# A change to a kernel

A Trainium2 kernel in raw Bass. Each change is traced through the code before it is run; then its result is given, and at the end why.

## The inputs

From the reference program:

~~~python
D_MODEL = 1024
BATCH = 1
SEQ = 256
DEPTH = 2
GRID_W = 64
CTX_LEN = 256
EPS = 1e-6
CONV_DIM = 512
CONV_WIDTH = 31
MLSTM_HEADS = 4
MLSTM_QK = 64
MLSTM_V = 128
MLSTM_CHUNK = 64
AB_SIZES = (CONV_DIM, CONV_DIM, MLSTM_HEADS * MLSTM_QK, MLSTM_HEADS * MLSTM_QK,
            MLSTM_HEADS * MLSTM_V, MLSTM_HEADS * MLSTM_V, 4 * MLSTM_HEADS)
AB_IN = sum(AB_SIZES)
AB_OUT = CONV_DIM + MLSTM_HEADS * MLSTM_V
MLA_HEADS = 16
MLA_Q_LORA = 512
MLA_KV_LORA = 256
MLA_NOPE = 64
MLA_ROPE = 32
MLA_V = 64
MLA_QK = MLA_NOPE + MLA_ROPE
MLA_IN = MLA_Q_LORA + MLA_KV_LORA + MLA_ROPE
ROPE_BASE = 10000.0
ATTN_BLOCK = 128
FFN_DIM = 2816
FFN_CONV_WIDTH = 3
HEAD_DIM = 64
ROPE_THETA = 10000.0
SWA_HEADS = 16
SWA_KV_HEADS = 4
SWA_WINDOW = 128
SWA_BLOCK = 128
SWA_Q = SWA_HEADS * HEAD_DIM
SWA_KV = SWA_KV_HEADS * HEAD_DIM
SWA_IN = SWA_Q + 2 * SWA_KV
NSA_HEADS = 16
NSA_KV_HEADS = 4
CMP_LEN = 32
CMP_STRIDE = 16
CMP_HIDDEN = 256
SEL_BLOCK = 64
SEL_TOPN = 16
NSA_WINDOW = 512
def setup_inputs(seed=0):
    out = dict(first_inputs(seed))
    for name, value in second_inputs(seed + 1).items():
        if name != "x":
            out[name + "_2"] = value
    return out
def setup_inputs(seed=0):
    import zlib
    import numpy as np
    out = dict(_drawn_inputs(seed))
    spreads = {}
    factors = {'ab_conv_b': 6.993,
     'ab_ln_b': 8.0,
     'ab_head_gain': 3.324,
     'mla_q_norm': 7.595,
     'mla_kv_norm': 4.507,
     'mla_q_gain': 8.0,
     'mla_k_gain': 8.0,
     'ffn_conv_b': 6.928,
     'a_sinks_2': 22.32,
     'b_cmp_pos_k_2': 8.0,
     'b_cmp_pos_v_2': 3.825,
     'b_cmp_k_w1_2': 4.328,
     'b_cmp_k_w2_2': 3.83}
    for name, (base, spread) in spreads.items():
        noise = np.random.default_rng([zlib.crc32(name.encode()), seed]).standard_normal(out[name].shape)
        drawn = base * np.exp(spread * noise) if base else spread * noise
        out[name] = jnp.asarray(drawn.astype(out[name].dtype))
    for name, factor in factors.items():
        out[name] = (out[name] * factor).astype(out[name].dtype)
    return out
~~~

## The kernel

This version passes the check below. Parts that the changes do not touch are left out, as marked.

~~~python
import math
import numpy as np
import concourse.bass as bass
from concourse import mybir
from concourse.alu_op_type import AluOpType as ALU
F32 = mybir.dt.float32
BF16 = mybir.dt.bfloat16
U32 = mybir.dt.uint32
ACT = mybir.ActivationFunctionType
AX = mybir.AxisListType
P = 128
D = 1024
KD = D // P
T = 256
TT = T // P
NTOK = 2 * T
CONV, TAPS = 512, 31
PAD = (TAPS - 1) // 2
HEADS_M, QK_M, V_M = 4, 64, 128
H_MLA, NOPE, ROPE, V_MLA = 16, 64, 32, 64
QK_MLA = NOPE + ROPE
QL, KVL = 512, 256
FFN = 2816
FC = FFN // P
H2, HD, KV2 = 16, 64, 4
G2 = H2 // KV2
# ... lines 27 to 32 stand in the diff
ALPHA = (2 * 2) ** 0.25
NEG = -1e30
NS = 7
SLOT = 2048
UNIT = KD * P
DUNIT = 256
UPS = SLOT // UNIT
DPS = SLOT // DUNIT
DQ = D // DUNIT
PLAN = [
    ("ada0", 24), ("ab", 11), ("ada1", 24), ("ab_out", 4),
    ("ffn0_up", FC), ("ffn0_down", FC * DQ // DPS),
    ("mla_in", 3), ("mla_uq", 3), ("mla_ukv", 2), ("mla_out", 4),
    ("ffn1_up", FC), ("ffn1_down", FC * DQ // DPS),
# ... lines 47 to 51 left out
BASE = {}
NSLOT = 0
for _name, _count in PLAN:
    BASE[_name] = NSLOT
    NSLOT += _count
TABLE = [
    ("c", 16), ("ada_b", 96), ("conv_w", 4 * TAPS), ("conv_b", 4), ("ln_g", 4), ("ln_b", 4),
    ("head_gain", 4), ("gate_b", 1), ("q_norm", 4), ("kv_norm", 2), ("q_gain", QK_MLA),
    ("k_gain", QK_MLA), ("ffn_cw", 2 * FC * 3), ("ffn_cb", 2 * FC), ("kr_w", KD * ROPE),
    ("ng_w", KD * 48), ("w2k", 2 * P), ("w2v", 2 * HD), ("router", KD * NEXP), ("sinks", H2),
    ("pos_k", LP), ("pos_v", LP), ("ln2_g", 4 * KD), ("ln2_b", 4 * KD),
    ("ident", P), ("over1024", P), ("over512", P), ("over256", P),
# ... lines 64 to 70 stand in the diff
for _name, _count in TABLE:
    COL[_name] = (NTAB, _count)
    NTAB += _count
ARENA = 24600
def program(nc, stream, table, x_in, out, upto=None):
    ctx_sems = {}
    def sem(name):
# ... lines 78 to 80 left out
    ring = nc.alloc_sbuf_tensor("ring", [P, NS, SLOT], F32)
    x = nc.alloc_sbuf_tensor("x", [P, KD, NTOK], F32)
    h = nc.alloc_sbuf_tensor("h", [P, KD, NTOK], F32)
# ... lines 84 to 90 left out
    arena = nc.alloc_sbuf_tensor("arena", [P, ARENA], F32)
    ps = nc.alloc_psum_tensor("ps", [P, 8, 512], F32)
    def col(name):
        a, n = COL[name]
        return tab[:, a:a + n]
    def carve(*sizes):
        at, found = 0, []
        for n in sizes:
            found.append(arena[:, at:at + n])
            at += n
        assert at <= ARENA, at
        return found
    ident = col("ident")
    table_ready, x_ready = sem("table_ready"), sem("x_ready")
    masks_ready, slot_read, out_stored = sem("masks_ready"), sem("slot_read"), sem("out_stored")
    weights_ready = [sem(f"weights_ready_{s}") for s in range(NS)]
    class Steps:
        def __init__(self, eng, name):
            self.eng, self.sem, self.n = eng, sem(name), 0
        def add(self, ins):
            ins.then_inc(self.sem, 1)
            self.n += 1
            return self.n
        def settle(self, n=None):
            self.eng.wait_ge(self.sem, self.n if n is None else n)
    class Slots:
        def __init__(self, pe):
            self.pe, self.n = pe, 0
        def take(self):
            s = self.n % NS
            self.pe.wait_ge(weights_ready[s], 16 * (self.n // NS + 1))
# ... lines 122 to 136 left out
    def slots_read(eng, stage, n):
        eng.wait_ge(slot_read, BASE[stage] + n)
    def units(slot):
        return slot.rearrange("p (u k c) -> p u k c", u=UPS, k=KD)
    stages = []
    def start():
        def scalar(act):
            act.eng.wait_ge(table_ready, 16)
            nc.scalar.activation(silu_c[:, :, :], col("c").rearrange("p (k s) -> p k s", k=KD),
                                 ACT.Silu).then_inc(sem("silu_c_ready"), 1)
# ... lines 147 to 154 left out
        return dict(name="start", scalar=scalar, vector=vector, tensor=tensor)
    def ada_products(pe, layer, first, count):
# ... lines 157 to 160 left out
        for s in range(first, first + count):
# ... lines 162 to 167 left out
            mm.then_inc(slot_read, 1)
# ... lines 169 to 177 left out
        return dict(name="ada0", tensor=lambda pe: ada_products(pe, 0, 0, 24),
                    vector=lambda dve: ada_vectors(dve, 0))
    def modulate(name, layer, c0, shift, after):
        W = NTOK - c0
# ... lines 182 to 186 left out
        def scalar(act):
# ... lines 188 to 192 left out
            nc.scalar.activation(std, ps[:, 6, 0:W], ACT.Sqrt, bias=col("eps6")).then_inc(G["std"], 1)
# ... lines 194 to 204 left out
                mm = nc.tensor.matmul(ps[:, 6, 0:W], col("over1024"), sq[:, k, :],
                                      start=(k == 0), stop=(k == KD - 1))
# ... lines 207 to 215 left out
        return dict(name=name, tensor=tensor, scalar=scalar, vector=vector)
    def h_block_ready(pe, name, c0, k):
        signals[name].wait(pe.eng, "h", (k + 1) * (2 if c0 == 0 else 1))
    def mixer0():
        UW = T + 2 * PAD
        (u0, u, qk, v1, sig_o, gi, lfs, cum, rows, mx, neg, zero, gcol, ecol, dg, dec, hs, tmp) = carve(
            4 * 2 * UW, 4 * NTOK, 4 * NTOK, 4 * HEADS_M * (V_M + 1), 4 * NTOK, NTOK, NTOK, NTOK, NTOK,
            NTOK, NTOK, NTOK, 4 * P, 32, 4 * P, 2 * 4 * NTOK // 2 * 1, 4 * NTOK, 4 * NTOK)
# ... lines 224 to 234 left out
        sg = tmp.rearrange("p (b t) -> p b t", b=4)
        sm = col("m_mask").rearrange("p (d t) -> p d t", d=2)
# ... lines 237 to 244 left out
        def tensor(pe):
            eng = pe.eng
            for b in range(4):
# ... lines 248 to 256 left out
                mm.then_inc(slot_read, 1)
# ... lines 258 to 260 left out
            mm.then_inc(slot_read, 1)
            for s, banks in enumerate([(5, 6), (0, 1)]):
# ... lines 263 to 269 left out
                mm.then_inc(slot_read, 1)
            eng.wait_ge(sem("conv_in_ready"), 4)
            eng.wait_ge(sem("m_qk_ready"), 2)
            for s in range(2):
# ... lines 274 to 278 left out
                mm.then_inc(slot_read, 1)
# ... lines 280 to 282 left out
            for s, banks in enumerate([(0, 1), (4, 2)]):
# ... lines 284 to 288 left out
                mm.then_inc(slot_read, 1)
# ... lines 290 to 338 left out
        def scalar(act):
# ... lines 340 to 357 left out
            for t, bank in enumerate((2, 3, 5, 6)):
                nc.scalar.activation(v1[:, t, :, 0:V_M], ps[:, bank, :].rearrange("p (h v) -> p h v", h=HEADS_M),
                                     ACT.Copy).then_inc(sem("m_v_ready"), 1)
# ... lines 361 to 367 left out
            for d in range(2):
                ins = nc.scalar.activation(ecol[:, :, d, :], gcol[:, :, 32 + 64 * d:32 + 64 * d + HEADS_M], ACT.Exp)
            ins.then_inc(sem("m_ecol_ready"), 1)
            for i in range(2 * HEADS_M):
# ... lines 372 to 380 left out
                for j in range(4):
                    ins = nc.scalar.activation(dec[:, j, j * P:(j + 1) * P], dg[:, j, :], ACT.Exp,
                                               bias=gcol[:, j, 64 * d + hd:64 * d + hd + 1])
                ins.then_inc(sem("m_decay_ready"), 1)
            for b in range(4):
                eng.wait_ge(sem("conv_centred"), b + 1)
                nc.scalar.activation(sg[:, b, :], u[:, b, :], ACT.Square).then_inc(sem("conv_square_ready"), 1)
            eng.wait_ge(sem("conv_var_done"), 1)
            nc.scalar.activation(gi, ps[:, 4, :], ACT.Sqrt, bias=col("eps6")).then_inc(sem("conv_std_ready"), 1)
# ... lines 390 to 396 left out
        def gpsimd(pool):
# ... lines 398 to 401 left out
            nc.gpsimd.memset(zero, 0.0).then_inc(sem("m_borders_ready"), 1)
        def vector(dve):
# ... lines 404 to 458 left out
            for i in range(2 * HEADS_M):
# ... lines 460 to 468 left out
                for j in range(4):
                    for a, b in spans[d][j]:
                        ins = nc.vector.tensor_tensor(dec[:, j, a * P:b * P], dec[:, j, a * P:b * P],
                                                      ps[:, j, a * P:b * P], ALU.mult)
                ins.then_inc(sem("m_weights_ready"), 1)
# ... lines 474 to 523 left out
        return dict(name=name, tensor=tensor, scalar=scalar, vector=vector, gpsimd=gpsimd)
    def out_proj(name, plan, c0, ready, layer=None, gate=None, src=None):
        G = Signals("residual", name, x=KD)
        W = NTOK - c0
# ... lines 528 to 541 left out
        return dict(name=name, tensor=tensor, vector=vector)
    def residual(m, y, c0, layer, gate, signal):
# ... lines 544 to 548 left out
        for t0, s in segs:
            ins = nc.vector.scalar_tensor_tensor(x[:, m, t0:t0 + T], y[:, t0 - c0:t0 - c0 + T],
# ... lines 551 to 553 left out
    def ffn(name, nblk, c0, conv, layer, gate, h_ready, src):
        W = NTOK - c0
        nseg = W // T
        G = Signals("ffn", name, hidden=nblk, conv=nblk if conv else 0, act=nblk)
        R = Signals("residual", name, x=KD)
        hid, t1, t2 = carve(nblk * W, 2 * W, 2 * W)
        hid = hid.rearrange("p (f t) -> p f t", f=nblk)
        t1 = t1.rearrange("p (b t) -> p b t", b=2)
        t2 = t2.rearrange("p (b t) -> p b t", b=2)
# ... lines 563 to 624 left out
        return dict(name=name, tensor=tensor, scalar=scalar, vector=vector)
    def attention(name, n_it, scores, segments, factors, values, exp_scale, before):
# ... lines 627 to 663 left out
        def scalar(act):
            for step in range(n_it + 2):
                if step < n_it:
# ... lines 667 to 671 left out
                    for n, (bank, c0, w, pc) in enumerate(segs):
                        ins = nc.scalar.activation(p[:, it % 2, pc:pc + w], ps[:, bank, c0:c0 + w], ACT.Exp,
# ... lines 674 to 677 left out
                        if name == "swa":
                            ins = nc.scalar.activation(st[:, it % 2, 12:13], col("sinks")[:, it // TT:it // TT + 1],
# ... lines 680 to 688 left out
        def vector(dve):
            for step in range(n_it + 2):
                if step >= 2:
# ... lines 692 to 698 left out
                    ins = nc.vector.tensor_copy(pt[:, b, 0:len(full), :],
                                                ps[:, 4 + b, 0:len(full) * P].rearrange("p (j t) -> p j t", t=P))
                    for j, (c, n, _) in enumerate(vs):
                        if n != P:
                            srcp = ps[0:n, 4 + b, j * P:(j + 1) * P] if j < 4 else ps[0:n, 2 + b, P:2 * P]
                            ins = nc.vector.tensor_copy(pt[0:n, b, j, :], srcp)
# ... lines 705 to 728 left out
                if 1 <= step <= n_it:
# ... lines 730 to 739 left out
                    for n, (bank, c0, w, pc) in enumerate(segs):
                        ins = nc.vector.tensor_scalar(p[:, b, pc:pc + w], p[:, b, pc:pc + w], st[:, b, 16 + n:17 + n],
                                                      None, ALU.mult)
                    ins.then_inc(G["probs"], 1)
        return dict(name=name, tensor=tensor, scalar=scalar, vector=vector)
    KT0, QT0, V0 = 0, H_MLA * NTOK, H_MLA * NTOK + H_MLA * T
    ATT_BASE = V0 + 4 * H_MLA * V_MLA
    def mla_proj():
# ... lines 748 to 768 left out
        S = lambda s: sem(f"mla_{s}")
# ... lines 770 to 835 left out
        def scalar(act):
# ... lines 837 to 846 left out
            nc.scalar.activation(stk, ps[:, 7, :], ACT.Sqrt, bias=col("eps6")).then_inc(S("stk"), 1)
            eng.wait_ge(S("msq"), 1)
            nc.scalar.activation(stq, ps[:, 6, 0:T], ACT.Sqrt, bias=col("eps6")).then_inc(S("stq"), 1)
# ... lines 850 to 854 left out
            for n, (kind, t) in enumerate(tiles):
# ... lines 856 to 861 left out
                else:
# ... lines 863 to 867 left out
                    nc.scalar.activation(tile[:, :, NOPE:QK_MLA], kr[:, t:t + 1, :].to_broadcast([P, H_MLA, ROPE]),
                                         ACT.Copy).then_inc(S("tile"), 1)
# ... lines 870 to 883 left out
        def turned_out(eng, unit, n, c):
# ... lines 885 to 888 left out
            if unit is nc.scalar:
                if 4 * n + c:
                    eng.wait_ge(S("turned"), 4 * n + c)
                nc.scalar.activation(dst, src, ACT.Copy).then_inc(S("turned"), 1)
# ... lines 893 to 895 left out
        def vector(dve):
# ... lines 897 to 902 left out
            for b in range(2):
                nc.vector.scalar_tensor_tensor(ckn[:, b, :], ps[:, 4 + b, :], col("kv_norm")[:, b:b + 1], rk,
                                               ALU.mult, ALU.mult).then_inc(S("ckn"), 1)
# ... lines 906 to 908 left out
            for b in range(4):
                nc.vector.scalar_tensor_tensor(cqn[:, b, :], ps[:, b, 0:T], col("q_norm")[:, b:b + 1], rq,
                                               ALU.mult, ALU.mult).then_inc(S("cqn"), 1)
            c1 = col("cos1").rearrange("p (t o c) -> p t o c", t=TT, o=1)
            s1 = col("sin1").rearrange("p (t o c) -> p t o c", t=TT, o=1)
            for n, (kind, t) in enumerate(tiles):
# ... lines 915 to 921 left out
                nc.vector.tensor_reduce(st[:, 0:16], sq[:, :, :], AX.X, ALU.add).then_inc(S("ss"), 1)
# ... lines 923 to 931 left out
                ins = nc.vector.tensor_tensor(tile[:, :, :], tile[:, :, :], gain.to_broadcast([P, H_MLA, QK_MLA]),
                                              ALU.mult)
                if not rotate:
                    ins.then_inc(S("rotated"), 1)
# ... lines 936 to 950 left out
        return dict(name=name, tensor=tensor, scalar=scalar, vector=vector)
# ... lines 952 to 963 left out
    def layer_norm(name, after, which):
# ... lines 965 to 971 left out
                mm = nc.tensor.matmul(ps[:, 0, 0:T], col("over1024"), x[:, k, T:NTOK], start=(k == 0), stop=(k == KD - 1))
# ... lines 973 to 975 left out
                mm = nc.tensor.matmul(ps[:, 1, 0:T], col("over1024"), sq[:, k, :], start=(k == 0), stop=(k == KD - 1))
            mm.then_inc(G["var"], 1)
        def vector(dve):
# ... lines 979 to 987 left out
            for k in range(KD):
                nc.vector.tensor_tensor(cen[:, k, :], cen[:, k, :], rstd, ALU.mult).then_inc(G["scaled"], 1)
        def scalar(act):
# ... lines 991 to 994 left out
            nc.scalar.activation(std, ps[:, 1, 0:T], ACT.Sqrt, bias=col("eps5")).then_inc(G["std"], 1)
# ... lines 996 to 1001 left out
        return dict(name=name, tensor=tensor, scalar=scalar, vector=vector)
    def swa():
        name = "swa_in"
        q, k, v, qr, kr, t1 = carve(KD * T, 2 * T, TT * T, KD * T, KV2 * T, 4 * T)
# ... lines 1006 to 1010 left out
        t1 = t1.rearrange("p (n t) -> p n t", n=4)
        S = lambda s: sem(f"swa_{s}")
# ... lines 1013 to 1015 left out
        def tensor(pe):
            for s in range(5):
# ... lines 1018 to 1026 left out
                mm.then_inc(slot_read, 1)
# ... lines 1028 to 1033 left out
            mm.then_inc(slot_read, 1)
            rotate_tensor(pe, name, jobs, lambda n: pe.eng.wait_ge(S("copied"), 10), (4, 5, 6, 7))
        def scalar(act):
            for b in range(10):
                slots_read(act.eng, "swa_in", b // 2 + 1)
                dst = q[:, b, :] if b < 8 else k[:, b - 8, :]
                nc.scalar.activation(dst, ps[:, b % 8, 0:T], ACT.Copy).then_inc(S("copied"), 1)
            slots_read(act.eng, "swa_in", 6)
            for t in range(TT):
                nc.scalar.activation(v[:, t, :], ps[:, 2 + t, 0:T], ACT.Copy).then_inc(S("v"), 1)
        def vector(dve):
            rotate_vector(dve, name, jobs, t1, (4, 5, 6, 7))
        def scores(it):
            head, i = it // TT, it % TT
            half = slice(64 * (head % 2), 64 * (head % 2) + 64)
            W = (i + 1) * P
# ... lines 1050 to 1054 left out
        def before(eng):
# ... lines 1056 to 1063 left out
        return dict(name=name, tensor=tensor, scalar=scalar, vector=vector), att
# ... lines 1065 to 1076 left out
    def rotate_vector(dve, name, jobs, t1, banks):
        for n, (src, plain, rot, dst) in enumerate(jobs):
            a = banks[2 * (n % 2)]
            dve.eng.wait_ge(sem(f"{name}_turn"), n + 1)
            signal = sem(f"{name}_rotated")
            if rot is None:
                pieces = [(slice(0, P), 0, T, dst)] if not isinstance(dst, list) else dst
                for part, c0, c1, d in pieces:
                    ins = nc.vector.tensor_copy(d, ps[part, a, c0:c1])
                ins.then_inc(signal, 1)
# ... lines 1087 to 1092 left out
            for part, c0, c1, d in pieces:
                ins = nc.vector.tensor_tensor(d, u[part, c0:c1], w[part, c0:c1], ALU.add)
            ins.then_inc(signal, 1)
    def nsa():
        name = "nsa_in"
        q, kk_, v, gates, ksr, kwr, t1, cmpk, cmpv, blk, hidc, vcc, kcc = carve(
# ... lines 1099 to 1106 left out
        t1 = t1.rearrange("p (n t) -> p n t", n=4)
# ... lines 1108 to 1113 left out
        S = lambda s: sem(f"nsa_{s}")
# ... lines 1115 to 1127 left out
        def tensor(pe):
            eng = pe.eng
            for s in range(8):
# ... lines 1131 to 1139 left out
                mm.then_inc(slot_read, 1)
            eng.wait_ge(S("copied"), 10)
            for s in range(2):
# ... lines 1143 to 1147 left out
                mm.then_inc(slot_read, 1)
# ... lines 1149 to 1156 left out
            for n in range(2):
# ... lines 1158 to 1160 left out
                for m in range(2):
# ... lines 1162 to 1165 left out
                    mm.then_inc(slot_read, 1)
            w2k = col("w2k").rearrange("p (m c) -> p m c", m=2)
            w2v = col("w2v").rearrange("p (m c) -> p m c", m=2)
            eng.wait_ge(S("hid"), 1)
# ... lines 1170 to 1173 left out
            eng.wait_ge(S("hid"), 2)
# ... lines 1175 to 1180 left out
        def scalar(act):
            eng = act.eng
            for b in range(16):
                slots_read(eng, "nsa_in", b // 2 + 1)
                dst = q[:, b, :] if b < 8 else kvs[:, (b - 8) // 2, b % 2, :]
                nc.scalar.activation(dst, ps[:, b % 8, 0:T], ACT.Copy).then_inc(S("copied"), 1)
# ... lines 1187 to 1193 left out
            for n in range(2):
                slots_read(eng, "nsa_cmp", 2 * (n + 1))
                nc.scalar.activation(hidc[:, n, :, :], ps[:, n, 0:P].rearrange("p (m c) -> p m c", m=2)[:, :, 0:NB],
                                     ACT.Gelu_apprx_tanh).then_inc(S("hid"), 1)
            eng.wait_ge(S("kcc_done"), 1)
            nc.scalar.activation(kcc, ps[:, 3, 0:NB], ACT.Copy).then_inc(S("kcc"), 1)
            eng.wait_ge(S("vcc_done"), 1)
            nc.scalar.activation(vcc[0:NCMP, :, :], ps[0:NCMP, 2, 0:KV2 * HD].rearrange("p (g c) -> p g c", g=KV2),
                                 ACT.Copy).then_inc(S("vcc"), 1)
        def vector(dve):
# ... lines 1204 to 1210 left out
            for n, (src, pos) in enumerate([(cmpk, "pos_k"), (cmpv, "pos_v")]):
                for l in range(LP):
                    ins = nc.vector.tensor_scalar(
# ... lines 1214 to 1216 left out
                ins.then_inc(S("blk"), 1)
        def scores(it):
# ... lines 1219 to 1221 left out
            W = (i + 1) * P
# ... lines 1223 to 1230 left out
        def segments(it):
            W = (it % TT + 1) * P
            return [(it % 2, 0, W, 0), (it % 2, W, W, W), (2 + it % 2, 0, NCMP, 2 * W)]
        def factors(dve, it, rec):
            head, i = it // TT, it % TT
            dve.add(nc.vector.tensor_tensor(rec[:, 0:2], rec[:, 0:2], gates[:, i, 3 * head + 1:3 * head + 3], ALU.mult))
            dve.add(nc.vector.tensor_tensor(rec[:, 2:3], rec[:, 2:3], gates[:, i, 3 * head:3 * head + 1], ALU.mult))
            dve.settle()
        def values(it):
            head, i = it // TT, it % TT
            g = head // G2
            W = (i + 1) * P
            vals = [(n * W + j * P, P, v[:, j, n, g * HD:(g + 1) * HD]) for n in range(2) for j in range(i + 1)]
            return vals + [(2 * W, NCMP, vcc[0:NCMP, g, :])]
        def before(eng):
            eng.wait_ge(sem("nsa_in_rotated"), len(jobs))
            eng.wait_ge(S("kcc"), 1)
            eng.wait_ge(S("vcc"), 1)
        att = attention("nsa", H2 * TT, scores, segments, factors, values, HD ** -0.5,
# ... lines 1250 to 1267 stand in the diff
            for k in range(KD):
                signals["ln3"].wait(eng, "x", k + 1)
            for t in range(TT):
                for k in range(KD):
# ... lines 1272 to 1334 stand in the diff
            for t in range(TT):
                dve.add(nc.vector.max(mx8[:, t, :], lg[:, t, :]))
            dve.settle()
            for t in range(TT):
                dve.add(nc.vector.max_index(ix8u[:, t, :], mx8[:, t, :], lg[:, t, :]))
# ... lines 1340 to 1345 stand in the diff
            dve.add(nc.vector.reciprocal(sm[:, 10:12], sm[:, 8:10]))
            dve.settle()
# ... lines 1348 to 1388 stand in the diff
    def done(name, key):
        return lambda eng, n=None: signals[name].wait(eng, key, KD if n is None else n)
    def mixer0_ready(eng):
        eng.wait_ge(sem("mix0_cat"), 4)
        eng.wait_ge(sem("mix0_cat_h"), 4)
    def moe_ready(eng, n):
        eng.wait_ge(sem("moe_x"), n)
# ... lines 1396 to 1407 left out
    add(ffn("swiglu", F2, T, False, None, None, lambda pe, k: signals["ln1"].wait(pe.eng, "x", k + 1), x))
# ... lines 1409 to 1420 left out
    class Engine:
        def __init__(self, eng, steps):
            self.eng = eng
            own = Steps(eng, steps)
            self.add, self.settle = own.add, own.settle
            self.slots = Slots(eng)
    def run(engine, part):
        for s in stages:
            if part in s:
                s[part](engine)
    with nc.Block() as block:
        @block.sync
        def _(sp):
            sp.dma_start(tab[:, :], table).then_inc(table_ready, 16)
            sp.dma_start(ring[:, 0, :], stream[0]).then_inc(weights_ready[0], 16)
            sp.dma_start(x[:, :, :], x_in).then_inc(x_ready, 16)
            for s in range(1, NS):
                sp.dma_start(ring[:, s, :], stream[s]).then_inc(weights_ready[s], 16)
            with sp.Fori(1, used // NS) as r:
                for s in range(NS):
                    sp.wait_ge(slot_read, r * NS + (s + 1 - NS))
                    sp.dma_start(ring[:, s, :], stream[bass.ds(r * NS + s, 1), :, :].rearrange("o p c -> (o p) c"))\
                      .then_inc(weights_ready[s], 16)
# ... lines 1444 to 1449 stand in the diff
        @block.tensor
        def _(pe):
            run(Engine(pe, "tensor_steps"), "tensor")
        @block.scalar
        def _(act):
            run(Engine(act, "scalar_steps"), "scalar")
        @block.vector
        def _(dve):
            run(Engine(dve, "vector_steps"), "vector")
        @block.gpsimd
        def _(pool):
            run(Engine(pool, "gpsimd_steps"), "gpsimd")
# ... lines 1462 to 1469 left out
def rows_of(w, k):
    n = w.shape[0] // (k * P)
    return w.reshape(n, k, P, w.shape[1]).transpose(0, 2, 1, 3).reshape(n, P, k * w.shape[1])
def pairs(g, v):
    a, b = blocks(g), blocks(v)
    return np.stack([a, b], 1).reshape(-1, P, a.shape[2])
def down(w):
    f = w.shape[0] // P
    return w.reshape(f, P, DQ, DUNIT).transpose(2, 0, 1, 3).reshape(DQ * f, P, DUNIT)
def weight_stream(i):
# ... lines 1480 to 1491 left out
    parts = {
        "ada0": [blocks(i["ada_w"][0])],
        "ada1": [blocks(i["ada_w"][1])],
        "ab": [pairs(a, g), np.concatenate([blocks(gp), np.zeros((1, P, UNIT), ab.dtype)]), blocks(q), blocks(k),
               rows_of(v, 4), blocks(o)],
        "ab_out": [blocks(i["ab_w_out"][0])],
        "mla_in": [blocks(mi[:, 0:QL]), blocks(mi[:, QL:QL + KVL])],
        "mla_uq": [rows_of(uq[:, 512 * n:512 * n + 512], 4) for n in range(3)],
        "mla_ukv": [np.concatenate([rows_of(ukv[:, 512 * n:512 * n + 512], 2) for n in range(4)])],
        "mla_out": [blocks(i["mla_w_out"][0])],
        "swa_in": [blocks(sw[:, 0:1280]), rows_of(sw[:, 1280:1536], 8)],
        "swa_out": [blocks(i["a_w_out_2"][0])],
        "swiglu_up": [pairs(i["ffn_w_gate_2"][0], i["ffn_w_up_2"][0])],
        "swiglu_down": [down(i["ffn_w_down_2"][0])],
        "nsa_in": [blocks(qn), blocks(kc), blocks(vc), blocks(ks), blocks(kw),
# ... lines 1507 to 1513 stand in the diff
        w = i["ffn_w_in"][n]
        parts[f"ffn{n}_up"] = [pairs(w[:, 0:FFN], w[:, FFN:2 * FFN])]
        parts[f"ffn{n}_down"] = [down(i["ffn_w_out"][n])]
    stream = np.zeros((NSLOT, P, SLOT), np.float32)
    for name, count in PLAN:
        at = BASE[name]
        for u in parts[name]:
            s = slots_of(u)
            stream[at:at + len(s)] = s
            at += len(s)
        assert at == BASE[name] + count, (name, at - BASE[name], count)
    return stream
def columns(v):
    return v.reshape(-1, P).T
def resident_table(i):
    t = np.zeros((P, NTAB), np.float32)
    def put(name, a):
        c, n = COL[name]
        a = np.asarray(a, np.float32).reshape(-1, n)
        t[0:a.shape[0], c:c + n] = a
# ... lines 1534 to 1582 left out
    row = np.repeat(np.arange(T // grid, dtype=f32), grid)
    pos = np.tile(np.arange(grid, dtype=f32), T // grid)
    inv = f32(10000.0) ** (-np.arange(0, half, 2, dtype=f32) / f32(half))
    ang = np.concatenate([row[:, None] * inv, pos[:, None] * inv], 1).astype(f32)
    put("cos1", np.cos(ang).reshape(TT, P, 16).transpose(1, 0, 2))
    put("sin1", np.sin(ang).reshape(TT, P, 16).transpose(1, 0, 2))
    a, b = np.arange(P)[:, None], np.arange(P)[None, :]
    put("causal", np.where(b <= a, 0.0, NEG))
    put("band", np.where(b > a, 0.0, NEG))
    put("m_mask", np.stack([np.where(a <= b, 0.0, NEG), np.where(a >= b, 0.0, NEG)], 1))
    end = CMP_STRIDE * np.arange(16) + CMP_LEN - 1
    q = np.arange(T).reshape(TT, P).T[:, :, None]
# ... lines 1595 to 1601 stand in the diff
def kernel(**inputs):
    import concourse.bacc as bacc
    from concourse.bass_utils import run_bass_kernel_spmd
    i = {n: np.asarray(a) for n, a in inputs.items()}
    tokens = np.concatenate([i["ctx"][0], i["x"][0]], 0)
    arrays = {
        "in_stream_dram": weight_stream(i),
        "in_table_dram": resident_table(i),
        "in_x_dram": np.ascontiguousarray(tokens.reshape(NTOK, KD, P).transpose(2, 1, 0)),
# ... lines 1611 to 1618 left out
~~~

## The check

Each version is built for the chip and then run in the instruction-level simulator with its race detector on. The run must end, and the outputs must be finite and agree with the reference within bounds. A version can fail by a data race, a semaphore race, a deadlock, NaN or inf, wrong values, a read of memory that it has not written, or a refusal by the build. The simulator fills memory that was never written with NaN and refuses most reads of bytes that still belong to an earlier tile.

## Change 1, to the kernel above

~~~diff
--- before.py
+++ after.py
@@ -27,6 +27,7 @@
 FF2 = 3584
 F2 = FF2 // P
 NEXP = 8
+EXTRA = (2 * T - 1) // (P + 1)
 CMP_LEN, CMP_STRIDE, CMP_HID = 32, 16, 256
 NCMP = (T - CMP_LEN) // CMP_STRIDE + 1
 LP = CMP_LEN * HD // P
@@ -64,7 +65,7 @@
     ("rot", P), ("dup0", P), ("dup1", P), ("rdup0", P), ("rdup1", P),
     ("cos2", T), ("sin2", T), ("cos1", TT * 16), ("sin1", TT * 16),
     ("causal", P), ("band", P), ("m_mask", 2 * P), ("cmp_mask", TT * 16), ("cmp_valid", TT),
-    ("iota", NEXP), ("eps6", 1), ("eps5", 1),
+    ("iota", P), ("before", P), ("eps6", 1), ("eps5", 1),
 ]
 COL = {}
 NTAB = 0
@@ -1250,18 +1251,55 @@
                         before)
         return dict(name=name, tensor=tensor, scalar=scalar, vector=vector), att
     def moe():
-        gbc, hid, t1, t2, lg, mx8, ix8, gT, gate, sm = carve(
-            NEXP * T, F2 * T, 2 * T, 2 * T, TT * NEXP, TT * NEXP, TT * NEXP, T, TT * NEXP, 64)
-        gbc = gbc.rearrange("p (e t) -> p e t", e=NEXP)
-        hid = hid.rearrange("p (f t) -> p f t", f=F2)
-        t1 = t1.rearrange("p (b t) -> p b t", b=2)
-        t2 = t2.rearrange("p (b t) -> p b t", b=2)
+        NR = NEXP + EXTRA
+        NU, ND = F2, F2 * D // SLOT
+        NSL = NU + ND
+        GRP = 4
+        NG = NU // GRP
+        FAR = 1e6
+        x_tok, xc, hid, t1, S_, Sg, GT, y, lg, mx8, ix8, pick, gate, RK, GV, sel, part, sm = carve(
+            TT * D, KD * P, F2 * P, 2 * GRP * P, TT * P, TT * P, T, D, TT * NEXP, TT * NEXP, TT * NEXP,
+            2 * TT * NEXP, TT * NEXP, TT * (NR + 1), TT * (NR + 1), EXTRA * NEXP, EXTRA * NEXP, 96)
+        x_tok = x_tok.rearrange("p (t k c) -> p t k c", t=TT, k=KD)
+        xc = xc.rearrange("p (k s) -> p k s", k=KD)
+        hid = hid.rearrange("p (f s) -> p f s", f=F2)
+        t1 = t1.rearrange("p (b c) -> p b c", b=2)
+        S_ = S_.rearrange("p (t s) -> p t s", t=TT)
+        Sg = Sg.rearrange("p (t s) -> p t s", t=TT)
         lg = lg.rearrange("p (t e) -> p t e", t=TT)
         mx8 = mx8.rearrange("p (t e) -> p t e", t=TT)
         ix8u = ix8.bitcast(U32).rearrange("p (t e) -> p t e", t=TT)
+        pick = pick.rearrange("p (n t e) -> p n t e", n=2, t=TT)
         gate = gate.rearrange("p (t e) -> p t e", t=TT)
-        NU, ND = F2, F2 * DQ // DPS
+        RK = RK.rearrange("p (t r) -> p t r", t=TT)
+        GV = GV.rearrange("p (t r) -> p t r", t=TT)
+        sel = sel.rearrange("p (j e) -> p j e", j=EXTRA)
+        part = part.rearrange("p (j e) -> p j e", j=EXTRA)
+        rounds_u = nc.alloc_sbuf_tensor("rounds", [P, 1 + EXTRA], U32)
+        first = BASE["moe"]
         S = lambda s: sem(f"moe_{s}")
+        iota8 = col("iota")[:, 0:NEXP]
+        def round_count(eng):
+            eng.wait_ge(S("rounds"), 1)
+            return eng.value_load(rounds_u[0:1, 0:1], min_val=NEXP, max_val=NR)
+        def extra_slots(sync):
+            sp = sync.eng
+            n = round_count(sp)
+            with sp.If(n > NEXP):
+                with sp.Fori(NEXP, n) as r:
+                    e = sp.value_load(rounds_u[0:1, bass.ds(r - (NEXP - 1), 1)], min_val=0, max_val=NEXP - 1)
+                    for i in range(NSL):
+                        s = (first + i) % NS
+                        sp.wait_ge(slot_read, r * NSL + (first + i + 1 - NS))
+                        sp.dma_start(ring[:, s, :],
+                                     stream[bass.ds(e * NSL + (first + i), 1), :, :].rearrange("o p c -> (o p) c"))\
+                          .then_inc(weights_ready[s], 16)
+        def gather(eng):
+            for k in range(KD):
+                for t in range(TT):
+                    mm = nc.tensor.matmul(ps[:, 2 + k // 4, (k % 4) * P:(k % 4 + 1) * P], x_tok[:, t, k, :],
+                                          S_[:, t, :], start=(t == 0), stop=(t == TT - 1))
+            mm.then_inc(S("gathered"), 1)
         def tensor(pe):
             eng = pe.eng
             rw = col("router").rearrange("p (k e) -> p k e", k=KD)
@@ -1272,63 +1310,99 @@
                     mm = nc.tensor.matmul(ps[:, 7, t * NEXP:(t + 1) * NEXP], x[:, k, T + t * P:T + (t + 1) * P],
                                           rw[:, k, :], start=(k == 0), stop=(k == KD - 1))
             mm.then_inc(S("logits"), 1)
-            eng.wait_ge(S("gate"), 1)
             for t in range(TT):
-                mm = nc.tensor.transpose(ps[0:NEXP, 6, t * P:(t + 1) * P], gate[:, t, :], ident)
-            mm.then_inc(S("gate_turn"), 1)
-            eng.wait_ge(S("gT"), 1)
-            for e in range(NEXP):
-                mm = nc.tensor.matmul(ps[:, e // 2, (e % 2) * T:(e % 2 + 1) * T],
-                                      ident[0:NEXP, e:e + 1].to_broadcast([NEXP, P]), gT[0:NEXP, :],
-                                      start=True, stop=True)
-            mm.then_inc(S("spread"), 1)
-            first = pe.slots.n
-            assert first == BASE["moe"]
-            eng.wait_ge(S("gbc"), 1)
-            with eng.Fori(0, NEXP) as e:
+                for k in range(KD):
+                    mm = nc.tensor.transpose(ps[:, 2 + 2 * t + k // 4, (k % 4) * P:(k % 4 + 1) * P],
+                                             x[:, k, T + t * P:T + (t + 1) * P], ident)
+                mm.then_inc(S("x_turn"), 1)
+            eng.wait_ge(S("picked"), 1)
+            R = ps[:, 7, 64:64 + 3 * NEXP].rearrange("p (n e) -> p n e", n=3)
+            for c, ops in enumerate([[("before", 0)], [("before", 1), ("over1024", 0)],
+                                     [("over1024", 0), ("over1024", 1)]]):
+                ops = [(m, n, t) for m, t in ops for n in range(2)]
+                for j, (m, n, t) in enumerate(ops):
+                    mm = nc.tensor.matmul(R[:, c, :], col(m), pick[:, n, t, :], start=(j == 0), stop=(j == len(ops) - 1))
+            mm.then_inc(S("ranked"), 1)
+            eng.wait_ge(S("x_tok"), 2)
+            eng.wait_ge(S("sel"), 1)
+            gather(eng)
+            n = round_count(eng)
+            with eng.Fori(0, n) as r:
                 def slot(i):
-                    n = first + i
-                    eng.wait_ge(weights_ready[n % NS], e * (16 * (NU + ND) // NS) + 16 * (n // NS + 1))
-                    return ring[:, n % NS, :]
-                for f in range(NU):
-                    w = units(slot(f))
-                    eng.wait_ge(S("hidden"), e * NU + (f + 1))
+                    eng.wait_ge(weights_ready[(first + i) % NS], r * (16 * NSL // NS) + 16 * ((first + i) // NS + 1))
+                    return ring[:, (first + i) % NS, :]
+                eng.wait_ge(S("xc_act"), r + 1)
+                eng.wait_ge(S("xc_dve"), r + 1)
+                for g in range(NG):
+                    if g >= 2:
+                        eng.wait_ge(S("hidden"), r * NG + (g - 1))
+                    for j in range(GRP):
+                        w = units(slot(GRP * g + j))
+                        for c in range(2):
+                            for k in range(KD):
+                                mm = nc.tensor.matmul(ps[:, 2 * (g % 2) + c, j * P:(j + 1) * P], w[:, c, k, :],
+                                                      xc[:, k, :], start=(k == 0), stop=(k == KD - 1))
+                        mm.then_inc(slot_read, 1)
+                    if g == 2:
+                        eng.wait_ge(S("sg"), r + 1)
+                        eng.wait_ge(S("sum"), r * 4 + 2)
+                        for t in range(TT):
+                            mm = nc.tensor.transpose(ps[:, 6, t * P:(t + 1) * P], Sg[:, t, :], ident)
+                        mm.then_inc(S("sg_turn"), 1)
+                for f in range(F2):
+                    if f % GRP == 0:
+                        eng.wait_ge(S("hidden"), r * NG + (f // GRP + 1))
+                    if f % 2 == 0:
+                        w = slot(NU + f // 2).rearrange("p (f c) -> p f c", f=2)
                     for c in range(2):
-                        for k in range(KD):
-                            mm = nc.tensor.matmul(ps[:, 2 * (f % 2) + c, 0:T], w[:, c, k, :], x[:, k, T:NTOK],
-                                                  start=(k == 0), stop=(k == KD - 1))
-                    mm.then_inc(slot_read, 1)
-                eng.wait_ge(S("hidden"), e * NU + (NU + 2))
-                w = None
-                for qd in range(DQ):
-                    eng.wait_ge(S("quarter"), e * DQ + (qd + 1))
-                    for f in range(F2):
-                        n = qd * F2 + f
-                        if n % DPS == 0:
-                            w = slot(NU + n // DPS).rearrange("p (n m c) -> p n m c", n=DPS, m=2)
-                        for m in range(2):
-                            mm = nc.tensor.matmul(ps[:, 4 + 2 * (qd % 2) + m, 0:T], w[:, n % DPS, m, :], hid[:, f, :],
-                                                  start=(f == 0), stop=(f == F2 - 1))
-                        if n % DPS == DPS - 1:
-                            mm.then_inc(slot_read, 1)
+                        mm = nc.tensor.matmul(ps[:, 4 + c, :], hid[:, f, :], w[:, f % 2, c * 512:(c + 1) * 512],
+                                              start=(f == 0), stop=(f == F2 - 1))
+                    if f % 2 == 1:
+                        mm.then_inc(slot_read, 1)
+                eng.wait_ge(S("sel"), r + 2)
+                gather(eng)
+                eng.wait_ge(S("GT"), r + 1)
+                eng.wait_ge(S("y_act"), r + 1)
+                eng.wait_ge(S("y_dve"), r + 1)
+                for j in range(4):
+                    for m in range(2):
+                        c = (2 * j + m) * P
+                        mm = nc.tensor.matmul(ps[:, (6, 7, 4, 5)[j], m * T:(m + 1) * T], y[:, c:c + P], GT[:, :],
+                                              start=True, stop=True)
+                    mm.then_inc(S("spread"), 1)
         def scalar(act):
             eng = act.eng
             eng.wait_ge(S("logits"), 1)
             nc.scalar.activation(lg[:, :, :], ps[:, 7, 0:TT * NEXP].rearrange("p (t e) -> p t e", t=TT), ACT.Copy)\
               .then_inc(S("lg"), 1)
+            for t in range(TT):
+                eng.wait_ge(S("x_turn"), t + 1)
+                nc.scalar.activation(x_tok[:, t, :, :], ps[:, 2 + 2 * t:4 + 2 * t, :].rearrange("p a (k c) -> p (a k) c", c=P),
+                                     ACT.Copy).then_inc(S("x_tok"), 1)
             eng.wait_ge(S("diff"), 1)
             nc.scalar.activation(sm[:, 2:4], sm[:, 0:2], ACT.Exp).then_inc(S("exp"), 1)
-            eng.wait_ge(S("gate_turn"), 1)
-            nc.scalar.activation(gT[0:NEXP, :], ps[0:NEXP, 6, 0:T], ACT.Copy).then_inc(S("gT"), 1)
-            eng.wait_ge(S("spread"), 1)
-            nc.scalar.activation(gbc[:, :, :], ps[:, 0:4, :].rearrange("p a (b t) -> p (a b) t", b=2), ACT.Copy)\
-              .then_inc(S("gbc"), 1)
-            first = BASE["moe"]
-            with eng.Fori(0, NEXP) as e:
-                for f in range(NU):
-                    eng.wait_ge(slot_read, e * (NU + ND) + (first + f + 1))
-                    eng.wait_ge(S("hidden"), e * NU + (f + 1))
-                    nc.scalar.activation(t1[:, f % 2, :], ps[:, 2 * (f % 2), 0:T], ACT.Silu).then_inc(S("silu"), 1)
+            eng.wait_ge(S("gathered"), 1)
+            nc.scalar.activation(xc[:, 0:4, :], ps[:, 2, :].rearrange("p (k s) -> p k s", k=4), ACT.Copy)\
+              .then_inc(S("xc_act"), 1)
+            n = round_count(eng)
+            with eng.Fori(0, n) as r:
+                for g in range(NG):
+                    eng.wait_ge(slot_read, r * NSL + (first + GRP * (g + 1)))
+                    if g >= 2:
+                        eng.wait_ge(S("hidden"), r * NG + (g - 1))
+                    nc.scalar.activation(t1[:, g % 2, :], ps[:, 2 * (g % 2), :], ACT.Silu).then_inc(S("silu"), 1)
+                    if g == 3:
+                        eng.wait_ge(S("sg_turn"), r + 1)
+                        nc.scalar.activation(GT[:, :], ps[:, 6, 0:T], ACT.Copy).then_inc(S("GT"), 1)
+                eng.wait_ge(slot_read, r * NSL + (first + NSL))
+                nc.scalar.activation(y[:, 0:512], ps[:, 4, :], ACT.Copy).then_inc(S("y_act"), 1)
+                eng.wait_ge(S("gathered"), r + 2)
+                nc.scalar.activation(xc[:, 0:4, :], ps[:, 2, :].rearrange("p (k s) -> p k s", k=4), ACT.Copy)\
+                  .then_inc(S("xc_act"), 1)
+        def select(r, signal):
+            for t in range(TT):
+                ins = nc.vector.tensor_scalar(S_[:, t, :], col("iota"), RK[:, t, r], None, ALU.is_equal)
+            ins.then_inc(signal, 1)
         def vector(dve):
             eng = dve.eng
             eng.wait_ge(S("lg"), 1)
@@ -1340,6 +1414,13 @@
             dve.settle()
             nc.vector.tensor_tensor(sm[:, 0:2], mx8[:, :, 1], mx8[:, :, 0], ALU.subtract).then_inc(S("diff"), 1)
             dve.add(nc.vector.tensor_copy(sm[:, 4:8].rearrange("p (t n) -> p t n", t=TT), ix8u[:, :, 0:2]))
+            dve.settle()
+            for t in range(TT):
+                for m in range(2):
+                    ins = nc.vector.tensor_scalar(pick[:, m, t, :], iota8, sm[:, 4 + 2 * t + m:5 + 2 * t + m], None,
+                                                  ALU.is_equal)
+            ins.then_inc(S("picked"), 1)
+            eng.wait_ge(S("picked"), 1)
             eng.wait_ge(S("exp"), 1)
             dve.add(nc.vector.tensor_scalar(sm[:, 8:10], sm[:, 2:4], 1.0, None, ALU.add))
             dve.settle()
@@ -1348,41 +1429,79 @@
             dve.add(nc.vector.tensor_tensor(sm[:, 12:14], sm[:, 10:12], sm[:, 2:4], ALU.mult))
             dve.settle()
             for t in range(TT):
-                dve.add(nc.vector.tensor_scalar(gate[:, t, :], col("iota"), sm[:, 4 + 2 * t:5 + 2 * t],
-                                                sm[:, 10 + t:11 + t], ALU.is_equal, ALU.mult))
-                dve.add(nc.vector.tensor_scalar(sm[:, 16 + 8 * t:24 + 8 * t], col("iota"), sm[:, 5 + 2 * t:6 + 2 * t],
-                                                sm[:, 12 + t:13 + t], ALU.is_equal, ALU.mult))
-            dve.settle()
-            nc.vector.tensor_tensor(gate[:, :, :], gate[:, :, :], sm[:, 16:32].rearrange("p (t e) -> p t e", t=TT),
-                                    ALU.add).then_inc(S("gate"), 1)
+                dve.add(nc.vector.tensor_scalar(gate[:, t, :], pick[:, 0, t, :], sm[:, 10 + t:11 + t], None, ALU.mult))
+            dve.settle()
+            for t in range(TT):
+                dve.add(nc.vector.scalar_tensor_tensor(GV[:, t, 0:NEXP], pick[:, 1, t, :], sm[:, 12 + t:13 + t],
+                                                       gate[:, t, :], ALU.mult, ALU.add))
+            dve.settle()
+            dve.add(nc.vector.tensor_tensor(gate[:, :, :], pick[:, 0, :, :], pick[:, 1, :, :], ALU.add))
+            dve.settle()
+            dve.add(nc.vector.tensor_scalar(gate[:, :, :], gate[:, :, :], -FAR, FAR, ALU.mult, ALU.add))
+            dve.add(nc.vector.memset(RK[:, :, NR:NR + 1], FAR))
+            dve.add(nc.vector.memset(GV[:, :, NR:NR + 1], 0.0))
+            dve.settle()
+            eng.wait_ge(S("ranked"), 1)
+            R = ps[:, 7, 64:64 + 3 * NEXP].rearrange("p (n e) -> p n e", n=3)
+            dve.add(nc.vector.scalar_tensor_tensor(RK[:, :, 0:NEXP], R[:, 0:2, :], float(D), gate[:, :, :],
+                                                   ALU.mult, ALU.add))
+            ovf, num, zero = sm[:, 24:32], sm[:, 32:40], sm[:, 40:48]
+            dve.add(nc.vector.tensor_scalar(ovf, R[:, 2, :], float(D), P + 0.5, ALU.mult, ALU.is_gt))
+            dve.add(nc.vector.memset(zero, 0.0))
+            dve.settle()
+            select(slice(0, 1), S("sel"))
+            dve.add(nc.vector.tensor_tensor_scan(num, ovf, zero, 0.0, ALU.add, ALU.add))
+            dve.settle()
+            for j in range(EXTRA):
+                dve.add(nc.vector.scalar_tensor_tensor(sel[:, j, :], num, float(j + 1), ovf, ALU.is_equal, ALU.mult))
+            dve.settle()
+            dve.add(nc.vector.tensor_scalar(sm[:, 48:49], num[:, NEXP - 1:NEXP], float(NEXP), None, ALU.add))
+            def chosen(row, out_):
+                dve.add(nc.vector.tensor_tensor(part[:, :, :], sel[:, :, :], row.to_broadcast([P, EXTRA, NEXP]), ALU.mult))
+                dve.settle()
+                dve.add(nc.vector.tensor_reduce(out_, part[:, :, :], AX.X, ALU.add))
+                dve.settle()
+            chosen(iota8.rearrange("p (o e) -> p o e", o=1), sm[:, 49:49 + EXTRA])
+            nc.vector.tensor_copy(rounds_u[:, :], sm[:, 48:49 + EXTRA]).then_inc(S("rounds"), 1)
+            for t in range(TT):
+                chosen(RK[:, t:t + 1, 0:NEXP], sm[:, 56:56 + EXTRA])
+                dve.add(nc.vector.tensor_scalar(RK[:, t, NEXP:NR], sm[:, 56:56 + EXTRA], float(P), None, ALU.subtract))
+                chosen(GV[:, t:t + 1, 0:NEXP], GV[:, t, NEXP:NR])
+            dve.settle()
             signals["ln3"].wait(eng, "x", KD)
-            for n in range(2):
-                ins = nc.vector.tensor_scalar(x[:, 4 * n:4 * n + 4, 0:T], x[:, 4 * n:4 * n + 4, T:NTOK], ALPHA, None,
-                                              ALU.mult)
-                ins.then_inc(S("quarter"), 1)
-            for n in range(2):
-                nc.vector.memset(sm[:, 32 + n:33 + n], 0.0).then_inc(S("hidden"), 1)
-            eng.wait_ge(S("gbc"), 1)
-            first = BASE["moe"]
-            with eng.Fori(0, NEXP) as e:
-                for f in range(NU):
-                    eng.wait_ge(S("silu"), e * NU + (f + 1))
-                    eng.wait_ge(S("hidden"), e * NU + (f + 1))
-                    nc.vector.tensor_tensor(t2[:, f % 2, :], t1[:, f % 2, :], ps[:, 2 * (f % 2) + 1, 0:T], ALU.mult)\
-                      .then_inc(S("product"), 1)
-                    eng.wait_ge(S("product"), e * NU + (f + 1))
-                    nc.vector.tensor_tensor(hid[:, f, :], t2[:, f % 2, :], gbc[:, bass.ds(e, 1), :].rearrange("p o t -> p (o t)"),
-                                            ALU.mult).then_inc(S("hidden"), 1)
-                for qd in range(DQ):
-                    eng.wait_ge(slot_read, e * (NU + ND) + (first + NU + -(-(qd + 1) * F2 // DPS)))
-                    eng.wait_ge(S("quarter"), e * DQ + 2)
-                    acc = x[:, 2 * qd:2 * qd + 2, 0:T]
-                    b0 = 4 + 2 * (qd % 2)
-                    nc.vector.tensor_tensor(acc, ps[:, b0:b0 + 2, 0:T], acc, ALU.add).then_inc(S("quarter"), 1)
-            eng.wait_ge(S("quarter"), NEXP * DQ + 2)
+            for m in range(2):
+                nc.vector.tensor_scalar(x[:, 4 * m:4 * m + 4, 0:T], x[:, 4 * m:4 * m + 4, T:NTOK], ALPHA, None,
+                                        ALU.mult).then_inc(S("sum"), 1)
+            eng.wait_ge(S("gathered"), 1)
+            nc.vector.tensor_copy(xc[:, 4:8, :], ps[:, 3, :].rearrange("p (k s) -> p k s", k=4)).then_inc(S("xc_dve"), 1)
+            n = round_count(eng)
+            with eng.Fori(0, n) as r:
+                for t in range(TT):
+                    ins = nc.vector.tensor_scalar(Sg[:, t, :], col("iota"), RK[:, t, bass.ds(r, 1)],
+                                                  GV[:, t, bass.ds(r, 1)], ALU.is_equal, ALU.mult)
+                ins.then_inc(S("sg"), 1)
+                for g in range(NG):
+                    eng.wait_ge(S("silu"), r * NG + (g + 1))
+                    nc.vector.tensor_tensor(hid[:, GRP * g:GRP * g + GRP, :],
+                                            t1[:, g % 2, :].rearrange("p (j s) -> p j s", j=GRP),
+                                            ps[:, 2 * (g % 2) + 1, :].rearrange("p (j s) -> p j s", j=GRP), ALU.mult)\
+                      .then_inc(S("hidden"), 1)
+                select(bass.ds(r + 1, 1), S("sel"))
+                eng.wait_ge(slot_read, r * NSL + (first + NSL))
+                nc.vector.tensor_copy(y[:, 512:D], ps[:, 5, :]).then_inc(S("y_dve"), 1)
+                eng.wait_ge(S("gathered"), r + 2)
+                nc.vector.tensor_copy(xc[:, 4:8, :], ps[:, 3, :].rearrange("p (k s) -> p k s", k=4))\
+                  .then_inc(S("xc_dve"), 1)
+                eng.wait_ge(S("sum"), r * 4 + 2)
+                for j in range(4):
+                    eng.wait_ge(S("spread"), r * 4 + (j + 1))
+                    acc = x[:, 2 * j:2 * j + 2, 0:T]
+                    nc.vector.tensor_tensor(acc, ps[:, (6, 7, 4, 5)[j], :].rearrange("p (m t) -> p m t", m=2), acc,
+                                            ALU.add).then_inc(S("sum"), 1)
+            eng.wait_ge(S("sum"), n * 4 + 2)
             for k in range(KD):
                 nc.vector.tensor_copy(x[:, k, T:NTOK], x[:, k, 0:T]).then_inc(S("x"), 1)
-        return dict(name="moe", tensor=tensor, scalar=scalar, vector=vector)
+        return dict(name="moe", tensor=tensor, scalar=scalar, vector=vector, sync=extra_slots)
     def add(*items):
         for s in items:
             stages.append(s)
@@ -1444,6 +1563,7 @@
             for n in range(used // NS * NS, used):
                 sp.wait_ge(slot_read, n + 1 - NS)
                 sp.dma_start(ring[:, n % NS, :], stream[n]).then_inc(weights_ready[n % NS], 16)
+            run(Engine(sp, "sync_steps"), "sync")
             signals[final].wait(sp, "x", KD)
             sp.dma_start(out, x[:, :, T:NTOK] if upto is None else x[:, :, :]).then_inc(out_stored, 16)
             sp.wait_ge(out_stored, 16)
@@ -1507,7 +1627,7 @@
                    rows_of(np.concatenate([vs, vw], 1), 4)],
         "nsa_cmp": [blocks(i["b_cmp_k_w1_2"][0]), blocks(i["b_cmp_v_w1_2"][0])],
         "nsa_out": [blocks(i["b_w_out_2"][0])],
-        "moe": sum(([pairs(i["moe_w_gate_2"][0][e], i["moe_w_up_2"][0][e]), down(i["moe_w_down_2"][0][e])]
+        "moe": sum(([pairs(i["moe_w_gate_2"][0][e], i["moe_w_up_2"][0][e]), rows_of(i["moe_w_down_2"][0][e], 1)]
                     for e in range(NEXP)), []),
     }
     for n in range(2):
@@ -1595,7 +1715,8 @@
     ok = (end[None, None, :] <= q) & (np.arange(16) < NCMP)
     put("cmp_mask", np.where(ok, 0.0, NEG))
     put("cmp_valid", ok.any(2))
-    put("iota", np.broadcast_to(np.arange(NEXP), (P, NEXP)))
+    put("iota", np.broadcast_to(np.arange(P), (P, P)))
+    put("before", np.where(a < b, 1.0 / D, 0.0))
     put("eps6", np.full((P, 1), 1e-6))
     put("eps5", np.full((P, 1), 1e-5))
     return t
~~~

### Trace

1. Diff, in order.
 - `EXTRA = (2*T-1)//(P+1)` = 511//129 = 3.
 - Table: `iota` grows from 8 to 128 columns, and `before` (128 columns) is new.
 - `moe()` is re-carved (x_tok, xc, hid, t1, S_, Sg, GT, y, RK, GV, sel, part, sm), with a new SBUF tensor `rounds`.
 - New `extra_slots` on sync, new `gather` into banks 2 and 3.
 - Tensor: turns in banks 2-5, ranks in bank 7, a loop of `n` rounds over banks 0-7.
 - Scalar and vector: matching loops; semaphores x_turn, x_tok, picked, ranked, sel, rounds, gathered, xc_act, xc_dve, sg, sg_turn, GT, y_act, y_dve, sum are new; gate, gate_turn, gT, gbc, quarter, product go.
 - Sync block runs stage part "sync". The stream packs the down weights with `rows_of(..., 1)`. Table rows for `iota` and `before`.

2. Sizes. F2 = 28, so NU = 28, ND = 28*1024/2048 = 14, NSL = 42, NG = 7, NR = 11. The old ND was 28*4/8 = 14, so the stream keeps its length. The large carve parts sum to 2048+1024+3584+1024+256+256+256+1024 = 9472 columns; the small ones add a few hundred, far below 24600. The table grows by 248 columns, 992 bytes; lines 84 to 90 are left out, so no total can be formed.

3. Weights. `rows_of(w_down, 1)` on [3584, 1024] gives 28 units of [128, 1024], two per slot, 14 slots. The reader takes `slot(NU + f // 2)` as `(f c)` with f=2 and column half c, so f=27 reads slot 41, second half. The product `hid[:, f, :]` (stationary) by [ffn, 512] gives [s, 512] in bank 4+c, matching `y[:, 0:512]` and `y[:, 512:D]`. The layout agrees.

4. Ring counts. Per round `slot_read` rises by 28 (one per j) plus 14 (odd f) = 42. PE waits for `r*96 + 16*((first+i)//7+1)`, and 42/7 = 6 uses per ring slot, 96. For r=8, sync waits `slot_read >= 8*42+first+i+1-7`, the continuation of the static stream when moe is its last part, and index `(first+i)%7` holds because 42%7 = 0. Expert `e` comes from `rounds_u[.., r-7]`, column 1 at r=8 and 3 at r=10; the stream row is `e*42+first+i`. Could sync stall PE by waiting on "rounds"? That wait comes only after every static slot is issued, and "rounds" depends on no slot of moe. It closes.

5. Router chain. Can the first writes hit live data? PE has waited `signals["ln3"]` for every k before logits and turns, so earlier reads of banks 2-5 and of the arena that fed x are over. ACT copies the turns from banks 2t+2..2t+3 into x_tok, and PE waits `x_tok >= 2` before the gather rewrites banks 2 and 3. Bank 7: ranks go to columns 64:88 after `picked`, which follows `lg`, so ACT's read of the logits is done. The three groups in bank 7 run one after another, so a start flag never clears an open sum; the Trainium skill's page "PSUM — Partial Sum Buffer" makes the bank × quadrant the unit cleared. The gather's groups in banks 2 and 3 also close before the next opens.

6. Ranks. `before` is 1/1024 where a < b, so column b sums earlier tokens; c=1 adds all of tile 0 through `over1024`; c=2 is the total. Multiplying by 1024 gives exact integers. RK = rank + 0 if picked, otherwise + 1e6, so `iota == RK` picks ranks 0-127 only. Overflow means a count > 128.5; 512 assignments allow at most 3 such experts, and each has at most 256 tokens, so one extra round each is enough. `num` is the running count, `sel[j]` marks the (j+1)th overflow expert, and column 8+j gets RK-128. An unused column holds -128 and selects nothing.

7. Same-engine order on DVE. Per the Trainium skill's page "VectorE: DVE Perf Modes", a read after write on that engine needs a wait. `pick` is followed by `wait_ge(S("picked"),1)`; gate, GV, RK, ovf, zero, num, sel and part each have `dve.settle()` before their reader. `sm[:, 48:49]` is written without its own settle, but `chosen` settles twice before `rounds_u` reads it. `sm[:, 56:59]` is rewritten for t=1 only after `chosen(GV...)` settled the t=0 subtraction. The last `settle` covers GV and RK before the loop. Nothing is exposed.

8. Round r=0, up part. PE waits xc_act >= 1 and xc_dve >= 1 (ACT wrote blocks 0-3 from bank 2, DVE 4-7 from bank 3). g=0 writes banks 0,1; g=1 banks 2,3, already read; g=2 waits hidden >= 1, g=6 waits >= 5. ACT waits first+4(g+1) slots, and from g=2 `hidden >= g-1` guards t1. DVE's `hidden` follows `silu`, so it implies ACT's read too. At g=2 PE waits sg >= 1 and sum >= 2, both given before DVE's g loop. No cycle.

9. Round r=0, down part. f=0,4,..,24 wait hidden 1..7. Banks 4,5 were last read by ACT's x_tok. ACT and DVE copy y after first+42. PE then waits sel >= 2, given by DVE after hidden 7, and gathers into banks 2,3; their last readers were g=5, covered by hidden 7. DVE's overwrite of S_ follows its `gathered >= 1`, so PE had finished with the old S_. PE waits GT, y_act, y_dve and spreads to banks 6,7,4,5. DVE passes y_dve, then `gathered >= 2`, then spread 1..4, and ends at sum 6. ACT passes y_act, gathered, xc_act 2. All progress.

10. Middle trip r=4. PE needs xc_act >= 5, given at the end of r=3. At g=2, sum >= 18 means 2+16, so all four accumulations of r=3 have read banks 6,7,4,5 before the turn into bank 6 and before the down writes. GT is rewritten only after sg_turn, which PE issues after its r=3 spreads. Sg is rewritten by DVE after spread 16, later than the r=3 turn. y is rewritten after the r=4 slots, later than the r=3 spreads. t1[0] at g=0 was last read by hidden 28, waited by PE before its r=4 slots. Each pair is ordered.

11. Last trip. n is 8 to 11. The select reads column n: at n=11 this is column NR, memset to 1e6; at n=8 it is -128 with no overflow. Both give a zero gather. DVE's `sum >= 4n+2` is met by its last add, and then x is copied and `S("x")` rises to 8 as the next stage expects. x's first half is zero-safe: it starts as ALPHA*x.

12. Values. x_tok columns are gathered, scaled only in Sg by GV, and scattered with GT [s, token] into [d, token]: ALPHA*x plus gated expert outputs, the old sum. S_, Sg, hid, y and GT are written whole before use, so no NaN source appears.

13. Legality. Every PSUM-reading vector op has one PSUM input; writes are fp32 to SBUF apart from U32 `ix8u` and `rounds`, also SBUF. Matmul outputs stay within a bank. Left over: register-indexed per-partition scalars `RK[:, t, bass.ds(r, 1)]`, `value_load` on four engines, runtime `Fori` bounds, and about ten more semaphores against the 256 on the core, of which some are reserved. The Trainium skill does not say that register-held scalar addresses are refused, and the semaphore total stands in omitted lines; these remain the uncertainty.

14. Weighing. No race, stall, wrong count or unwritten read was found. The riskiest new access is the reuse of banks 4-7 across rounds, closed by `eng.wait_ge(S("sum"), r * 4 + 2)`; the next risk is a build refusal of dynamic scalars or a semaphore shortage. The forecast is a pass.

Verdict before the run: it passes the check (chance of passing: 75 in 100).

### Result

The version failed with a data race.

~~~text
RaceCondition: Single-core race (core 0)
WRITE(arena) without proper synchronization with prior op WRITE(arena) which is Activation instruction #706, but this WRITE is only synchronized with Activation instructions through #705.
Prior Instruction I-8353 : ACT Activation wait:S[moe_gathered]>=R[Activation_tmp_8350] out=[dt.float32@arena_set+2048:[[24600, 128], [1, 512]]] in=[dt.float32@ps_set+1024:[[4096, 128], [1, 512]], 0, 1, 0] func=ActivationFunctionType.Copy  update:S[moe_xc_act]++1
Current Instruction I-11522 : DVE TensorTensor wait:S[ln_mean]>=4 out=[dt.float32@arena_set+2048:[[24600, 128], [1, 256]]] in=[dt.float32@x_set+256:[[4096, 128], [1, 256]], dt.float32@ps_set:[[4096, 128], [1, 256]]] op=AluOpType.subtract  update:S[ln_centred]++1
~~~

## Trying a fix

The prior write is ACT's closing copy of `ps[:, 2, :]` into `xc[:, 0:4, :]`: arena column 2048, 512 wide, bank 2, after `moe_gathered`, raising `moe_xc_act`. The current write is DVE's subtraction in a layer norm, 256 columns at the same 2048. The new loop refills `xc` even after its last gather. PE waits for `xc_act` only at the top of a round, so count n + 1 has no waiter. PE's last spread waits `y_act`, which is Activation #705; `spread`, `sum` and `S("x")` therefore cover ACT only that far, not #706. A repair can add an edge from count n + 1 to the hand-over of x. DVE can wait beside its final `sum` wait, before `S("x")` releases the next stage. DVE's own refill precedes the adds counted by that `sum` wait.

~~~diff
--- before.py
+++ after.py
@@ -1500,4 +1500,5 @@
                                             ALU.add).then_inc(S("sum"), 1)
             eng.wait_ge(S("sum"), n * 4 + 2)
+            eng.wait_ge(S("xc_act"), n + 1)
             for k in range(KD):
                 nc.vector.tensor_copy(x[:, k, T:NTOK], x[:, k, 0:T]).then_inc(S("x"), 1)
~~~

`xc_act` rises once before the loop and once per round, so n + 1 is its final value and covers #706. ACT reaches it from `gathered` n + 1, which PE raises before its last spreads, so the wait adds no cycle and no semaphore. The remaining risk is another access past the point where the simulator stopped, or wrong values hidden by the race. The last norm prints banks 0 and 1, whose readers PE already awaited; a pass is likely. Chance of passing: 89 in 100.

The patched version passed the check.

The run confirms that ordering scalar's closing refill before `S("x")` removes the reported race and that count n + 1 is reached; the patched version was not run on a chip. It cures the fault and keeps the whole change. It gives up only the overlap of that refill with vector's last copies of x and with the work that waits for them. Waiting for `xc_act` at r + 2 before the adds in vector's loop would serve too.

## Why change 1 failed

The rule is the message's: a write must be ordered after an earlier write of the same bytes by another engine. The Trainium skill's architecture overview agrees: engines run independently. Before the change vector waited `silu` for every activation in scalar's loop, so none was left open. A chip may lose centred values to the late copy, though the spreads, sums and mean matmuls in between make that improbable in time (not run).

The trace in hindsight. Step 11 treated the last trip as a matter of values: "Both give a zero gather". It assumed that a refill with useless contents has no ordering duty, yet it still writes the arena and reads PSUM. Step 9 had the needed fact, "ACT passes y_act, gathered, xc_act 2"; step 10 found that signal's reader at the start of the next round, and no step asked who reads it when no next round follows. That a later stage reuses these columns is to be expected from `carve`, which starts every call at column 0 of the arena; the layer norm's own carve stands in omitted lines, and the message shows where it writes.

Step 14's "No race, stall, wrong count or unwritten read was found" missed this race, and its riskiest access, banks 4-7, was not the one. Step 9's "All progress" is true, but it answers only the deadlock question.

To carry over. When a loop prefetches for its next trip with a compute instruction, count the increments of each refill against the largest wait on it: the final refill must be ordered before another engine's next use of its buffer, for example by a wait on its own signal or on that of a later compute instruction of the same engine, even if its contents are never used. Vector's own last refill needed no new wait, because the `sum` that it raises afterwards is awaited.
